# A change to a kernel

A Trainium2 kernel in raw Bass. Each change is traced through the code before it is run; then its result is given, and at the end why.

## The inputs

From the reference program:

~~~python
D_MODEL = 1024
BATCH = 1
SEQ = 1024
DEPTH = 1
N_MEM = 256
D_MIX = D_MODEL
D_A = D_MIX // 4
D_B = D_MIX // 4
D_C = D_MIX // 2
H_A = 4
H_B = 4
H_C = 4
DH_A = D_A // H_A
DH_B = D_B // H_B
DH_C = D_C // H_C
CHUNK = 128
CONV_B = 31
CONV_C = 4
CONV_F = 3
N_XHEADS = 4
DH_X = D_MODEL // N_XHEADS
D_FF = ((8 * D_MODEL // 3 + 255) // 256) * 256
D_IN = 2 * D_A + 2 * D_B + 2 * D_C + 2 * H_C
RMS_EPS = 1e-6
LN_EPS = 1e-5
CHUNK_2 = 64
D_MIX_2 = D_MODEL
SWA_HEAD_DIM = 64
SWA_HEADS = (D_MIX_2 // 2) // SWA_HEAD_DIM
SWA_KV_HEADS = 2
SWA_WIDTH = SWA_HEADS * SWA_HEAD_DIM
SWA_KV_WIDTH = SWA_KV_HEADS * SWA_HEAD_DIM
WINDOW = 128
WINDOW_CHUNKS = WINDOW // CHUNK_2
HGRN_HEAD_DIM = 128
HGRN_WIDTH = D_MIX_2 - SWA_WIDTH
HGRN_HEADS = HGRN_WIDTH // HGRN_HEAD_DIM
IN_SIZES = (SWA_WIDTH, SWA_KV_WIDTH, SWA_KV_WIDTH,
            HGRN_WIDTH, HGRN_WIDTH, HGRN_WIDTH, HGRN_WIDTH)
D_IN_2 = sum(IN_SIZES)
IN_SPLITS = [int(v) for v in np.cumsum(IN_SIZES)[:-1]]
def setup_inputs(seed=0):
    out = dict(first_inputs(seed))
    for name, value in second_inputs(seed + 1).items():
        if name != "x":
            out[name + "_2"] = value
    return out
def setup_inputs(seed=0):
    import zlib
    import numpy as np
    out = dict(_drawn_inputs(seed))
    spreads = {}
    factors = {'b_igate': 42.587,
     'ln_a_g': 8.0,
     'ln_a_b': 8.0,
     'conv_b_b': 2.668,
     'gn_b_g': 5.74,
     'gn_b_b': 4.96,
     'conv_c_b': 2.8,
     'hn_c_g': 5.831,
     'skip_c': 8.0,
     'norm_x_g': 8.0,
     'norm_mem_g': 8.0,
     'norm_ffn_g': 3.353,
     'conv_f_b': 4.245,
     'sinks_2': 64.0,
     'hgrn_lb_2': 6.256}
    for name, (base, spread) in spreads.items():
        noise = np.random.default_rng([zlib.crc32(name.encode()), seed]).standard_normal(out[name].shape)
        drawn = base * np.exp(spread * noise) if base else spread * noise
        out[name] = __import__('jax').numpy.asarray(drawn.astype(out[name].dtype))
    for name, factor in factors.items():
        out[name] = (out[name] * factor).astype(out[name].dtype)
    return out
~~~

## The kernel

This version passes the check below. Parts that the changes do not touch are left out, as marked.

~~~python
from contextlib import ExitStack
import numpy as np
import concourse.bass as bass
from concourse import mybir
F32 = mybir.dt.float32
F32R = mybir.dt.float32r
U32 = mybir.dt.uint32
ACT = mybir.ActivationFunctionType
ALU = mybir.AluOpType
AX = mybir.AxisListType.X
P = 128
T = 1024
D = 1024
KT = D // P
HALF = 512
# ... lines 16 to 18 left out
FT = 22
FC = FT // 2
# ... lines 21 to 29 left out
BLOCK0, PROD0 = {}, {}
_b = _p = 0
for _name, _nb, _np_ in STAGES:
    BLOCK0[_name], PROD0[_name] = _b, _p
# ... lines 34 to 39 left out
COL = {}
_c = 0
for _name, _n in COLS:
    COL[_name] = _c
    _c += _n
NCOLS = _c
CONSTS = [("ident", 128), ("ones", 128), ("blk", 128), ("ml_mask", 128), ("swa_rest", 256),
          ("swa_first", 256), ("hg_mask", 128), ("hg_reset", 512), ("sel", 512)]
CST = {}
_c = 0
for _name, _n in CONSTS:
    CST[_name] = _c
# ... lines 52 to 58 stand in the diff
STD0 = {"mix": (0, 0), "hn": (3, 4)}
FF0 = {"ffn1": 0, "ffn2": FT}
class Chain:
    def __init__(self, eng, sem):
        self.eng, self.sem, self.n, self.turn = eng, sem, 0, 0
    def link(self, ins):
        ins.then_inc(self.sem, 1)
        self.n += 1
        self.eng.wait_ge(self.sem, self.turn + self.n)
# ... lines 68 to 72 left out
def program(nc, ap):
    ctx = ExitStack()
    with ctx:
        semaphores = {}
        def s(name):
            if name not in semaphores:
                semaphores[name] = ctx.enter_context(nc.semaphore(name))
            return semaphores[name]
        def norm(what, name, n, per=KT):
            return s(what), per * NORMS.index(name) + n
        def operand_count(what, name, n):
            if name in ("m1", "m2"):
                return s("mem_lo"), KT * (name == "m2") + n
            return s(what), KT * OPERANDS.index(name) + n
        arena_cols = 53200
        ctx.enter_context(nc.sbuf_tensor("arena", [P, arena_cols], F32))
# ... lines 89 to 91 left out
        def place(name, shape, dt=F32, over=None, offset=0):
            size = -(-int(np.prod(shape[1:])) // 8) * 8
            if over is None:
                start = used[0]
                used[0] += size
            else:
                start = place_of[over] + offset
            place_of[name] = start
            assert used[0] <= arena_cols, used
            return nc.alloc_sbuf_tensor_at(name, shape, dt, offset=first_byte + 4 * start)
        act_hi = place("act_hi", [P, KT, T], F32R)
        act_lo = place("act_lo", [P, KT, T], F32R)
        w_raw = place("w_raw", [P, 2, KT * P])
        w_hi = place("w_hi", [P, 2, KT * P], F32R)
        w_lo = place("w_lo", [P, 2, KT * P], F32R)
        W = place("work", [P, FT, T])
        TMP = place("tmp", [P, 4, T])
        rstd = place("rstd", [P, T])
        cst = place("cst", [P, NKEPT])
        phase = place("phase", [P, 512])
# ... lines 112 to 117 stand in the diff
        m_lo = place("m_lo", [P, KT, MEM], F32R, over="work", offset=18 * T)
        hi_as_f32 = act_hi[:, :, :].bitcast(F32)
        lo_free = place("lo_free", [P, 4, T], over="act_lo", offset=4 * T)
        hi_free = place("hi_free", [P, 4, T], over="act_hi", offset=4 * T)
        G = ctx.enter_context(nc.psum_tensor("products", [P, 2, T], F32))
        N = ctx.enter_context(nc.psum_tensor("others", [P, 2, T], F32))
# ... lines 124 to 129 left out
        def col(name, k):
            return cols[:, COL[name] + k:COL[name] + k + 1]
# ... lines 132 to 138 left out
        sq = [TMP[:, 0, :], TMP[:, 1, :]]
        ssum, root = TMP[:, 2, :], TMP[:, 3, :]
        ident, ones, blk = const("ident"), const("ones"), const("blk")
# ... lines 142 to 154 left out
        ff_slots = [G[:, 0, :], G[:, 1, :], N[:, 1, :], N[:, 0, :]]
# ... lines 156 to 160 left out
        def hg(names):
            out = []
            for name in names.split():
                n = hg_names.index(name)
                v = (tflat[:, 512 * n:512 * n + 512] if n < 8 else
                     hi_free[:, n // 2 - 3, 512 * (n % 2):512 * (n % 2) + 512] if n < 12 else
                     rstd[:, 512 * (n - 12):512 * (n - 11)] if n < 14 else hi_free[:, 3, 512:1024])
                out.append(heads(v))
            return out
        sw_q = hi_free[:, 0, 0:512].rearrange("p (k t) -> p k t", k=4)
        sw_kv = hi_free[:, 0, 512:1024].rearrange("p (a t) -> p a t", a=2)
# ... lines 172 to 177 stand in the diff
        gm_tokens = hi_free[:, 2:4, :].rearrange("p a t -> p (a t)")
        block = ctx.enter_context(nc.Block())
        @block.sync
        def _(sp):
            def load(b, slot):
                sp.dma_start(w_raw[:, slot, :], ap["wstream"][b]).then_inc(s(f"weights_loaded{slot}"), 16)
            load(0, 0)
            load(1, 1)
            with sp.Fori(2, NBLOCKS - 1, 2) as b:
                for slot in range(2):
                    sp.wait_ge(s("weights_split"), b + slot - 1)
# ... lines 189 to 193 left out
        def _(pool):
# ... lines 195 to 197 left out
            def split(b, turn, slot, low_only=False):
                if low_only:
                    pool.wait_ge(s("kv_high"), low_only(b) + 1)
                else:
                    pool.wait_ge(s(f"weights_loaded{slot}"), 16 * (turn + 1))
                    if not isinstance(b, int) or b >= 2:
                        pool.wait_ge(s("product_quarters"), 4 * (b - 1))
                    pool.tensor_tensor(w_hi[:, slot, :], w_raw[:, slot, :], zeros, ALU.add)\
                        .then_inc(s("weights_high"), 1)
                    pool.wait_ge(s("weights_high"), b + (1 - made_elsewhere[0]))
                pool.tensor_tensor(w_lo[:, slot, :], w_raw[:, slot, :], w_hi[:, slot, :].bitcast(F32),
                                   ALU.subtract).then_inc(s("weights_split"), 1)
            made_elsewhere = [0]
            def relay(first, end, count0):
                pool.wait_ge(s("weights_split"), first)
# ... lines 213 to 216 left out
            def split_blocks(first, end, low_only=False):
                with pool.Fori(0, (end - first) // 2) as i:
                    for j in range(2):
                        split(i * 2 + (first + j), i + (first + j) // 2, (first + j) % 2, low_only)
                if (end - first) % 2:
                    split(end - 1, (end - 1) // 2, (end - 1) % 2, low_only)
                if low_only:
                    made_elsewhere[0] += end - first
            split(0, 0, 0)
# ... lines 226 to 232 stand in the diff
            for k in range(KT):
                pool.wait_ge(s("px_y"), k + 1)
                pool.tensor_tensor(W[:, k, :], W[:, k, :], W[:, 8 + k, :], ALU.add).then_inc(s("px_h"), 1)
            split_blocks(BLOCK0["ffn2"] + 2, NBLOCKS)
            for k in range(1, KT, 2):
                pool.wait_ge(s("pf_y"), k + 1)
                pool.tensor_tensor(W[:, k, :], W[:, k, :], W[:, 8 + k, :], ALU.add).then_inc(s("pf_h_odd"), 1)
        @block.tensor
        def _(pe):
            def room(p):
                if not isinstance(p, int) or p >= 2:
                    pe.wait_ge(s("evacuated"), p - 1)
            def ff_room(p):
                pe.wait_ge(s("evacuated"), p - 3)
            def project(b, p, ws, out, hi, lo, width=T, ready=None, beside=None, slots=2):
                pe.wait_ge(s("weights_split"), b + 1)
                if slots == 2:
                    room(p)
                else:
                    ff_room(p)
                n = min(width, HALF)
                for k in range(KT):
                    if ready:
                        pe.wait_ge(*(ready(k) if callable(ready) else operand_count("operand_lo", ready, k + 1)))
                    w = slice(k * P, (k + 1) * P)
                    for h in range(width // n):
                        c = slice(h * n, (h + 1) * n)
                        for i, (a, x) in enumerate(((w_hi, hi), (w_hi, lo), (w_lo, hi))):
                            last = pe.matmul(out[:, c], a[:, ws, w], x[:, k, c],
                                             start=(k == 0 and i == 0), stop=(k == KT - 1 and i == 2))
                    if beside:
                        beside(k)
                last.then_inc(s("product_quarters"), 4)
            def square_sum(name, k):
                pe.wait_ge(*norm("squares", name, k + 1))
                for h in range(2):
                    c = slice(h * HALF, (h + 1) * HALF)
                    last = pe.matmul(N[:, 0, c], ones, sq[k % 2][:, c], start=(k == 0), stop=(k == KT - 1))
                last.then_inc(s("squares_summed"), 1)
                if k == KT - 1:
                    pe.wait_ge(*norm("squares_summed", name, KT))
                    pe.sem_inc(s("token_sums"), 1)
            def gemm(name, n, ready, hi=act_hi, lo=act_lo, width=T, after_two=None, beside=None):
                b, p = BLOCK0[name], PROD0[name]
                peel = 2 + n % 2
                for j in range(peel):
                    project(b + j, p + j, (b + j) % 2, G[:, (p + j) % 2, :], hi, lo, width, ready if j == 0 else None,
                            beside if j == 0 else None)
                    if j == 1 and after_two:
                        after_two()
                with pe.Fori(peel, n, 2) as i:
                    for j in range(2):
                        project(i + (b + j), i + (p + j), (b + peel + j) % 2, G[:, (p + peel + j) % 2, :], hi, lo, width)
            def value_gemm(name):
                b, p = BLOCK0[name], PROD0[name]
                for g in range(2):
                    ps = (p + g) % 2
                    room(p + g)
                    for q in range(4):
# ... lines 292 to 301 left out
                        last.then_inc(s("product_quarters"), 4)
            def token_sums(name):
                pe.wait_ge(*norm("squares_summed", name, KT))
# ... lines 305 to 308 left out
            def norm_sums(name):
                return lambda: token_sums(name)
            def standardize(name, jobs, ready):
# ... lines 312 to 320 left out
                first = 0
                for n, (m, _, tiles) in enumerate(jobs):
                    pe.wait_ge(s("std_sq"), done + first + len(tiles))
# ... lines 324 to 435 left out
            def ffn(name):
# ... lines 437 to 445 left out
                def down(b, p, par, c):
                    for j in range(2):
                        pe.wait_ge(s("weights_split"), b + (j + 1))
                        for o in range(4):
# ... lines 450 to 460 left out
                            last.then_inc(s("product_quarters"), 1)
# ... lines 462 to 469 left out
            def mixer2():
                Q1, K1, K2, vs, AT, vtok, k2tok, S, *Q2 = hg("Q1 K1 K2 vs AT vtok k2tok S Q20 Q21")
                pe.wait_ge(s("evacuated"), PROD0["out2"])
# ... lines 473 to 535 left out
                        turn_hgrn(c + 1)
                scores(0)
                turn_values()
                turn_hgrn(0)
                chunk(0, 0)
                with pe.Fori(0, NCH // 2 - 1) as i:
# ... lines 542 to 547 stand in the diff
                                          [(s("cb_done"), 2), (s("evacuated"), PROD0["out1"])]])
            gmlp()
            mlstm()
            pe.wait_ge(s("ml_kept"), NCH + 1)
            standardize("hn", hn_jobs, [[(s("ml_h"), NCH + 1)]] * 4)
            pe.wait_ge(s("std_root"), STD0["hn"][0] + 1)
            gemm("out1", 8, lambda k: (s("y1_lo"), max(4, k + 1)), after_two=memory_sums("1"))
            def attention(x):
                gemm("k" + x, 8, "m" + x, m_hi, m_lo, MEM)
                value_gemm("v" + x)
                gemm("q" + x, 8, "q" + x, after_two=norm_sums("q" + x))
                cross(x)
                pe.wait_ge(s("xa_o_lo"), NCH + 1 + XA0[x])
# ... lines 561 to 568 stand in the diff
            pe.wait_ge(s("hg_squares"), NCH)
            for n in range(4):
                for h in range(2):
                    c = slice(h * HALF, (h + 1) * HALF)
                    last = pe.matmul(std_slots[n][:, c], ones, W[:, 16 + n, c], start=True, stop=True)
                last.then_inc(s("hr_sums"), 1)
# ... lines 575 to 582 left out
        def _(act):
            chain = Chain(act, s("act_chain"))
            def apart():
                act.wait_ge(s("consts"), 32)
            def squares(name, src, ready, before_last=None):
                for k in range(KT):
                    if k == KT - 1 and before_last:
                        before_last()
                    act.wait_ge(*ready(k))
                    if k >= 2:
                        act.wait_ge(*norm("squares_summed", name, k - 1))
                    act.activation(sq[k % 2], src(k), ACT.Square).then_inc(s("squares"), 1)
            def roots(name):
                act.wait_ge(*norm("token_sums", name, 1, 1))
                chain.link(act.activation(root, N[:, 0, :], ACT.Ln, bias=epsc[:, 0:1], scale=1.0 / D))
                act.activation(rstd[:, :], root, ACT.Exp, scale=-0.5).then_inc(s("roots"), 1)
            def weights_high(x, n):
                b = BLOCK0["k" + x] + n
                act.wait_ge(s(f"weights_loaded{b % 2}"), 16 * (b // 2 + 1))
                act.wait_ge(s("product_quarters"), 4 * (b - 1))
                act.activation(w_hi[:, b % 2, :], w_raw[:, b % 2, :], ACT.Copy).then_inc(s("kv_high"), 1)
            def split_high(name, src, gain, ready=None, beside=None):
                for k in range(KT):
# ... lines 606 to 609 left out
                    act.activation(act_hi[:, k, :], src(k), ACT.Identity, scale=col(gain, k)).then_inc(s("operand_hi"), 1)
            def standardize(name, jobs):
                job0, done = STD0[name]
                for t in range(sum(len(tiles) for _, _, tiles in jobs)):
                    act.wait_ge(s("std_centred"), done + t + 1)
                    tile = [tile for _, _, tiles in jobs for tile in tiles][t]
                    act.activation(hi_free[:, t, :], tile, ACT.Square).then_inc(s("std_sq"), 1)
# ... lines 617 to 619 left out
                for n in range(len(jobs)):
                    act.activation(lo_free[:, n, :], lo_free[:, n, :], ACT.Exp, scale=-0.5).then_inc(s("std_root"), 1)
            def load(dst, src, name):
                act.dma_start(dst, src).then_inc(s(name), 16)
# ... lines 624 to 635 left out
            for k in range(KT):
                act.wait_ge(s(f"x_in{k}"), 16)
                act.activation(act_hi[:, k, :], W[:, k, :], ACT.Identity, scale=col("mix1", k)).then_inc(s("operand_hi"), 1)
                if k >= 2:
                    act.wait_ge(*norm("squares_summed", "z1", k - 1))
                act.activation(sq[k % 2], W[:, k, :], ACT.Square).then_inc(s("squares"), 1)
# ... lines 642 to 647 left out
            act.activation(rowE[0:NH, :], rowE[0:NH, :], ACT.Ln, bias=1.0).then_inc(s("row_log"), 1)
            for n in range(2):
                act.wait_ge(s("evacuated"), E0 + 4 + n)
# ... lines 651 to 654 left out
            for n in range(4):
                act.wait_ge(s("evacuated"), E0 + 10 + n)
# ... lines 657 to 707 left out
            for n in range(4):
                act.wait_ge(s("ml_y"), n + 1)
                act.activation(act_hi[:, 4 + n, :], W[:, 4 + n, :], ACT.Copy).then_inc(s("y1_hi"), 1)
            act.wait_ge(s("y1_lo"), 8)
            def memory(x):
                mem = flat[:, 20 * T:22 * T]
                act.wait_ge(s(x + "_mem_in"), 16)
                act.activation(flat[:, 12 * T:14 * T], mem, ACT.Square).then_inc(s(x + "_mem_sq"), 1)
                act.wait_ge(s(x + "_mem_sums"), 1)
                chain.link(act.activation(W[:, 14, 0:MEM], N[:, 1, 0:MEM], ACT.Ln, bias=epsc[:, 0:1], scale=1.0 / D))
                act.activation(W[:, 14, 0:MEM], W[:, 14, 0:MEM], ACT.Exp, scale=-0.5).then_inc(s(x + "_mem_root"), 1)
                act.wait_ge(s(x + "_mem_scaled"), 1)
                for k in range(KT):
                    act.activation(m_hi[:, k, :], mem[:, k * MEM:(k + 1) * MEM], ACT.Identity, scale=col("mem" + x, k))\
                       .then_inc(s(x + "_mem_hi"), 1)
            def cross(x):
# ... lines 724 to 727 left out
                def stage(c, slot):
                    act.activation(qs[slot], queries_c[:, :, c, :], ACT.Copy).then_inc(s("xa_q_staged"), 1)
# ... lines 730 to 736 left out
                def chunk(c, slot, ahead=3):
                    act.wait_ge(s("xa_turned"), c + 1 + XA0[x])
                    act.activation(pT, N[:, 1, :], ACT.Copy).then_inc(s("xa_pT"), 1)
# ... lines 740 to 747 left out
                act.wait_ge(s("evacuated"), PROD0["xo" + x])
# ... lines 749 to 757 left out
            def ffn(name, two_tile_function):
                def hidden(c):
# ... lines 760 to 764 left out
                    if not isinstance(c, int):
                        act.wait_ge(q, c * 24 + 4 * (BLOCK0[name] + 4))
                    elif c:
                        act.wait_ge(q, 24 * c + 4 * (BLOCK0[name] + 4))
                    for j in range(2):
                        act.wait_ge(s("ff_hidden"), 2 * c + j + 1 + FF0[name])
# ... lines 771 to 774 left out
            ev = lambda name: (lambda k: (s("evacuated"), PROD0[name] + k + 1))
            h_tile = lambda k: W[:, k, :]
            y_tile = lambda k: W[:, 8 + k, :]
# ... lines 778 to 781 left out
            squares("q1", h_tile, ev("out1"), lambda: weights_high("1", 0))
            split_high("q1", h_tile, "x1", lambda k: (s("evacuated"), PROD0["k1"]), lambda k: weights_high("1", k) if k else None)
            for n in range(KT, 2 * KT):
                weights_high("1", n)
            roots("q1")
            cross("1")
            squares("ffn1", h_tile, ev("xo1"))
# ... lines 789 to 807 stand in the diff
                    act.activation(W[:, n, :], W[:, n, :], ACT.Sigmoid if 4 <= n < 8 else ACT.Silu)\
                       .then_inc(s("z2_act"), 1)
                if n == 7:
                    act.wait_ge(s("lb_diff"), 1)
                    act.activation(small[:, 48:52], small[:, 48:52], ACT.Exp).then_inc(s("lb_exp"), 1)
            act.wait_ge(s("evacuated"), PROD0["out2"])
# ... lines 814 to 820 left out
            def logs(c):
# ... lines 822 to 824 left out
                act.activation(lf, Wc[:, 4:8, c, :], ACT.Ln).then_inc(s("hg_log"), 1)
                act.activation(vs, Wc[:, 8:12, c, :], ACT.Copy).then_inc(s("hg_v"), 1)
            def exponentials(c, odd):
                act.wait_ge(s("hg_d"), 2 * c + 1)
                act.activation(E1, D1, ACT.Exp).then_inc(s("hg_exp"), 1)
                act.activation(E1n, D1, ACT.Exp, scale=-1.0).then_inc(s("hg_exp"), 1)
                act.activation(Eb[odd], b_, ACT.Exp).then_inc(s("hg_exp"), 1)
                act.wait_ge(s("hg_d"), 2 * c + 2)
                act.activation(K2, K2, ACT.Exp).then_inc(s("hg_exp"), 1)
            def mixer2(c, odd, ahead=True):
                act.wait_ge(s("sw_v_turned"), c + 1)
                act.activation(sw_v, Gf[:, 3 * HALF:3 * HALF + 256], ACT.Copy).then_inc(s("sw_v"), 1)
# ... lines 837 to 839 left out
                for g in range(2):
                    act.wait_ge(s("sw_negmax"), 2 * c + (g + 1))
                    for n in range(4 * g, 4 * g + 4):
                        act.activation(sw_pr[:, n * 256:(n + 1) * 256], sw_pr[:, n * 256:(n + 1) * 256], ACT.Exp,
                                       bias=small[:, 8 + n:9 + n], accum_out=small[:, 16 + n:17 + n])
# ... lines 845 to 859 left out
                act.activation(Wc[:, 16:20, c, :], Wc[:, 0:4, c, :], ACT.Square).then_inc(s("hg_squares"), 1)
# ... lines 861 to 872 left out
            def hgrn_root(n):
                act.activation(W[:, 16 + n, :], W[:, 16 + n, :], ACT.Exp, scale=-0.5).then_inc(s("hr_root"), 1)
            hgrn_root(0)
            for n in range(4):
                if n < 3:
                    hgrn_root(n + 1)
# ... lines 879 to 885 stand in the diff
                squares(name, y_tile, src_done, before_last)
                roots(name)
                for k in range(KT):
                    if beside:
                        beside(k)
                    act.wait_ge(s(name + "_h"), k + 1)
                    act.activation(act_hi[:, k, :], W[:, k, :], ACT.Identity, scale=col(gain, k)).then_inc(s("operand_hi"), 1)
                    if k >= 2:
# ... lines 894 to 900 stand in the diff
            roots("q2")
            cross("2")
            post("px", "ffn2", "ffn2", ev("xo2"))
            roots("ffn2")
            ffn("ffn2", ACT.Silu)
            squares("pf", y_tile, lambda k: (s("evacuated"), PROD0["ffn2"] + 12 * FC - KT + k + 1))
# ... lines 907 to 912 left out
        def _(dve):
            chain = Chain(dve, s("dve_chain"))
            link = chain.link
            def product(name, j, width=None):
                dve.wait_ge(s("product_quarters"), 4 * (j + (BLOCK0[name] + 1)) if not isinstance(j, int) else
                            4 * (BLOCK0[name] + 1 + j))
            def slot(name, j):
                return G[:, (PROD0[name] + j) % 2, :]
            def sums(name, k):
                dve.wait_ge(*norm("squares", name, k + 1))
                if k:
                    dve.wait_ge(*norm("squares_summed", name, k))
                    dve.tensor_tensor(ssum, ssum, sq[k % 2], ALU.add).then_inc(s("squares_summed"), 1)
                else:
                    dve.tensor_copy(ssum, sq[0]).then_inc(s("squares_summed"), 1)
            def have_rstd(name):
                dve.wait_ge(*norm("roots", name, 1, 1))
            def split_low(name, k, src, gain):
                dve.wait_ge(*operand_count("operand_hi", name, k + 1))
                dve.scalar_tensor_tensor(act_lo[:, k, :], src(k), col(gain, k), hi_as_f32[:, k, :], ALU.mult,
                                         ALU.subtract).then_inc(s("operand_lo"), 1)
            def low(name, k, tile, hi_count):
                dve.wait_ge(s(name + "_hi"), hi_count)
                dve.tensor_tensor(act_lo[:, k, :], tile, hi_as_f32[:, k, :], ALU.subtract).then_inc(s(name + "_lo"), 1)
# ... lines 937 to 950 left out
                    ins = dve.scalar_tensor_tensor(tile, tile, gain, lo_free[:, n, :], ALU.mult, ALU.mult)
                ins.then_inc(s("std_scaled"), 1)
            h_tile = lambda k: W[:, k, :]
            y_tile = lambda k: W[:, 8 + k, :]
            for free in ("ml_kept", "ml_h", "xa_o_lo", "sw_o_lo", "hg_kept", "hg_S"):
                dve.sem_inc(s(free), 1)
# ... lines 957 to 962 stand in the diff
            def evacuate(j, dst):
                product("z1", j)
                dve.tensor_tensor(dst, slot("z1", j), rstd[:, :], ALU.mult).then_inc(s("evacuated"), 1)
            def conv(acc, x, weight, bias, taps, lo, hi):
                for n in range(lo, hi):
# ... lines 968 to 979 left out
            dve.tensor_tensor(rowA, slot("z1", 0), rstd[:, :], ALU.mult).then_inc(s("evacuated"), 1)
            dve.wait_ge(s("evacuated"), 1)
# ... lines 982 to 1014 left out
            dve.wait_ge(s("evacuated"), 9)
# ... lines 1016 to 1100 left out
            def memory(x):
                mem = flat[:, 20 * T:22 * T]
                dve.wait_ge(s(x + "_mem_root"), 1)
                m3 = mem.rearrange("p (k m) -> p k m", m=MEM)
                dve.tensor_tensor(m3, m3, W[:, 14:15, 0:MEM].to_broadcast([P, KT, MEM]), ALU.mult)\
                   .then_inc(s(x + "_mem_scaled"), 1)
                dve.wait_ge(s(x + "_mem_scaled"), 1)
                for k in range(KT):
                    dve.wait_ge(s(x + "_mem_hi"), k + 1)
                    dve.scalar_tensor_tensor(m_lo[:, k, :], m3[:, k, :], col("mem" + x, k), m_hi[:, k, :].bitcast(F32),
                                             ALU.mult, ALU.subtract).then_inc(s("mem_lo"), 1)
# ... lines 1112 to 1131 left out
            def query_tiles(x):
                with dve.Fori(0, KT // 2) as n:
                    for j in range(2):
                        product("q" + x, n * 2 + j)
                        dve.scalar_tensor_tensor(queries[:, n * 2 + j, :], slot("q" + x, j), float(D // NH) ** -0.5,
                                                 rstd[:, :], ALU.mult, ALU.mult).then_inc(s("evacuated"), 1)
            def cross(x):
# ... lines 1139 to 1151 left out
                def low_part(c):
                    dve.wait_ge(s("xa_o_hi"), c + 1 + XA0[x])
                    dve.tensor_tensor(loc[:, :, c, :], G[:, 0, :].rearrange("p (k t) -> p k t", k=KT), hicf[:, :, c, :],
                                      ALU.subtract).then_inc(s("xa_o_lo"), 1)
# ... lines 1156 to 1168 left out
            def ffn(name, target, conv_tiles):
                cf = cols[:, COL["cf"]:COL["cf"] + 4 * FT].rearrange("p (c j) -> p c j", j=8)
                def hidden(c):
                    static = isinstance(c, int)
                    for j in range(4):
                        dve.wait_ge(s("product_quarters"), 24 * c + 4 * (BLOCK0[name] + 1 + j) if static
                                    else c * 24 + 4 * (BLOCK0[name] - 1 + j))
                        dve.tensor_tensor(TMP[:, j, :], ff_slots[j], rstd[:, :], ALU.mult).then_inc(s("evacuated"), 1)
                        if j < 2:
                            dve.wait_ge(s("evacuated"), c * 12 + (PROD0[name] + j + 1) if static
# ... lines 1179 to 1188 left out
                    for j in range(2):
                        dve.wait_ge(s("evacuated"), c * 12 + (PROD0[name] + j + 3) if static
                                    else c * 12 + (PROD0[name] + j - 5))
                        dve.wait_ge(s("ff_gate"), 2 * c + j + 1 + FF0[name])
                        dve.tensor_tensor(W[:, 16 + j, :], W[:, 16 + j, :], TMP[:, 2 + j, :], ALU.mult)\
                           .then_inc(s("ff_hidden"), 1)
# ... lines 1195 to 1199 left out
                def add_down(c):
                    for o in range(KT):
                        first = 4 * (BLOCK0[name] + 8) + o + 1
                        dve.wait_ge(s("product_quarters"), c * 24 + (first - 24))
                        dve.tensor_tensor(target(o), target(o), ff_slots[o % 4], ALU.add).then_inc(s("evacuated"), 1)
# ... lines 1205 to 1212 left out
                if conv_tiles:
                    chain.leave(FC - 1)
            def last_down(name, target, norm):
                for o in range(KT):
                    dve.wait_ge(s("product_quarters"), 4 * (BLOCK0[name] + 6 * FC - 2) + o + 1)
                    dve.tensor_tensor(target(o), target(o), ff_slots[o % 4], ALU.add).then_inc(s("evacuated"), 1)
# ... lines 1219 to 1225 stand in the diff
                        dve.wait_ge(*loaded(j))
                    if add:
                        ins = dve.tensor_tensor(target(j), target(j), slot(name, j), ALU.add)
                    else:
                        ins = dve.tensor_copy(target(j), slot(name, j))
# ... lines 1231 to 1236 stand in the diff
            def operand(name, gain):
                for k in range(KT):
                    split_low(name, k, h_tile, gain)
                have_rstd(name)
            to_tiles("out1", "q1", h_tile, True, lambda j: (s(f"x_in{j}"), 32), lambda: memory("1"))
            for k in range(KT):
                weights_low("1", k)
                split_low("q1", k, h_tile, "x1")
                if k > 1:
                    key("1", k - 2)
            last_keys_and_values("1")
            have_rstd("q1")
            query_tiles("1")
            cross("1")
# ... lines 1251 to 1269 stand in the diff
                    dve.sem_inc(s("lb_diff"), 1)
                    dve.wait_ge(s("lb_exp"), 1)
                    link(dve.tensor_scalar(small[:, 48:52], small[:, 48:52], 1.0, None, ALU.add))
                    link(dve.reciprocal(small[:, 48:52], small[:, 48:52]))
                    link(dve.tensor_scalar(small[:, 52:56], small[:, 48:52], -1.0, 1.0, ALU.mult, ALU.add))
# ... lines 1275 to 1277 left out
                if 8 < j <= 12:
                    n = j - 9
                    dve.wait_ge(s("z2_act"), 4 + n + 1)
                    dve.tensor_scalar(W[:, 4 + n, :], W[:, 4 + n, :], small[:, 52 + n:53 + n], small[:, 48 + n:49 + n],
                                      ALU.mult, ALU.add).then_inc(s("hg_f"), 1)
# ... lines 1283 to 1288 left out
            dve.wait_ge(s("evacuated"), PROD0["out2"])
# ... lines 1290 to 1295 left out
            def attention_low(c):
                dve.wait_ge(s("sw_o_hi"), c + 1)
                dve.tensor_tensor(loc[:, 0:4, c, :], Gb[0], hicf[:, 0:4, c, :], ALU.subtract).then_inc(s("sw_o_lo"), 1)
# ... lines 1299 to 1306 left out
            def weighted(c, odd):
                q_, f_ = Wc[:, 0:4, c, :], Wc[:, 4:8, c, :]
                dve.wait_ge(s("hg_exp"), 4 * c + 4)
                dve.scalar_tensor_tensor(K2, f_, 1.0, K2, ALU.subtract, ALU.mult, reverse0=True).then_inc(s("hg_qk"), 1)
                dve.scalar_tensor_tensor(Q1, q_, qscale, Q1, ALU.mult, ALU.mult).then_inc(s("hg_qk"), 1)
                dve.scalar_tensor_tensor(K1, f_, 1.0, K1, ALU.subtract, ALU.mult, reverse0=True).then_inc(s("hg_qk"), 1)
# ... lines 1313 to 1324 left out
            def mixer2(c, odd, ahead=True):
                first = isinstance(c, int) and c == 0
# ... lines 1327 to 1381 left out
            def post(name, nxt, post_gain, gain, loaded=None, beside=None):
                have_rstd(name)
                for k in range(KT):
                    if loaded:
                        dve.wait_ge(*loaded(k))
                    link(dve.scalar_tensor_tensor(root, W[:, 8 + k, :], col(post_gain, k), rstd[:, :], ALU.mult, ALU.mult))
                    dve.tensor_tensor(W[:, k, :], W[:, k, :], root, ALU.add).then_inc(s(name + "_h"), 1)
                    dve.wait_ge(s(name + "_h"), k + 1)
                    if beside:
                        beside(k)
                    if nxt and k:
                        split_low(nxt, k - 1, h_tile, gain)
                        sums(nxt, k - 1)
# ... lines 1395 to 1402 stand in the diff
            query_tiles("2")
            cross("2")
            to_tiles("xo2", "px", y_tile, False)
            have_rstd("px")
            for k in range(KT):
                normalised("px", k, "post_x")
                if k > 1:
                    dve.wait_ge(s("px_h"), k - 1)
                    split_low("ffn2", k - 2, h_tile, "ffn2")
            for k in (KT - 2, KT - 1):
                dve.wait_ge(s("px_h"), k + 1)
                split_low("ffn2", k, h_tile, "ffn2")
            have_rstd("ffn2")
            link(dve.memset(W[:, 8:16, :], 0.0))
            ffn("ffn2", y_tile, False)
            last_down("ffn2", y_tile, "pf")
            have_rstd("pf")
            for k in range(KT):
                normalised("pf", k, "post_ffn")
                if k % 2 == 0:
                    dve.wait_ge(s("pf_y"), k + 1)
                    dve.tensor_tensor(W[:, k, :], W[:, k, :], W[:, 8 + k, :], ALU.add).then_inc(s("pf_h"), 1)
# ... lines 1425 to 1459 left out
def kernel(**inputs):
# ... lines 1461 to 1468 left out
    z1 = np.concatenate([gates, w_in[:, 512:1024], w_in[:, 1024:1536], w_in[:, 0:512], w_in[:, 1536:2048]], 1)
    w2 = v["w_in_2"]
    pair = [64 * h + d for n in range(4) for h in (n, 4 + n) for d in range(64)]
    z2 = np.concatenate([w2[:, 768:2816], w2[:, 0:512][:, pair], w2[:, 512:768]], 1)
# ... lines 1473 to 1509 left out
    ap["parked"] = nc.dram_tensor("parked", (P, KT, T), F32, kind="Internal").ap()
# ... lines 1511 to 1513 left out
~~~

## The check

Each version is built for the chip and then run in the instruction-level simulator with its race detector on. The run must end, and the outputs must be finite and agree with the reference within bounds. A version can fail by a data race, a semaphore race, a deadlock, NaN or inf, wrong values, a read of memory that it has not written, or a refusal by the build. The simulator fills memory that was never written with NaN and refuses most reads of bytes that still belong to an earlier tile.

## Change 1, to the kernel above

~~~diff
--- before.py
+++ after.py
@@ -52,7 +52,7 @@
     _c += _n
 NCONST = _c
 NKEPT = CST["hg_reset"]
-NORMS = ["z1", "q1", "ffn1", "final", "z2", "pm", "q2", "px", "ffn2", "pf"]
+NORMS = ["z1", "q1", "ffn1", "pm", "q2", "px", "ffn2", "pf"]
 OPERANDS = ["z1", "q1", "ffn1", "z2", "q2", "ffn2"]
 KV0 = {"1": 0, "2": 2 * KT}
 XA0 = {"1": 0, "2": NCH}
@@ -112,6 +112,7 @@
         cols = place("cols", [P, NCOLS])
         small = place("small", [P, 64])
         epsc = place("epsc", [P, 2])
+        fold = place("fold", [P, 16])
         g_hi = place("g_hi", [P, 2, T], F32R, over="work", offset=18 * T)
         g_lo = place("g_lo", [P, 2, T], F32R, over="work", offset=20 * T)
         m_hi = place("m_hi", [P, KT, MEM], F32R, over="work", offset=16 * T)
@@ -172,6 +173,9 @@
         sw_v = hi_free[:, 3, 0:256]
         sw_pT = lo_free[:, 0:2, :].rearrange("p a t -> p (a t)")
         sw_pr = lo_free[:, 2:4, :].rearrange("p a t -> p (a t)")
+        parked_scale = nc.dram_tensor("parked_scale", (P, T), F32, kind="Internal").ap()
+        fin_sq = lambda k: W[:, 8 + k, :]
+        z2_scale, fin_sum2, fin_sum1 = TMP[:, 0, :], TMP[:, 1, :], TMP[:, 2, :]
         std_slots = [N[:, 0, :], N[:, 1, :], G[:, 0, :], G[:, 1, :]]
         mix_jobs = [(ones, 256, [W[:, 10, :], W[:, 11, :]]), (blk, 64, [W[:, 2, :]]), (blk, 64, [W[:, 3, :]])]
         hn_jobs = [(ones, P, [W[:, 4 + n, :]]) for n in range(4)]
@@ -226,7 +230,18 @@
             split(1, 0, 1)
             split_blocks(2, BLOCK0["k1"])
             relay(BLOCK0["k1"], BLOCK0["q1"], 0)
-            split_blocks(BLOCK0["q1"], BLOCK0["k2"])
+            split_blocks(BLOCK0["q1"], BLOCK0["z2"])
+            def add_squares(first, end):
+                for k in range(first, end):
+                    pool.wait_ge(s("fin_squares"), k + 1)
+                    if k > 1:
+                        pool.wait_ge(s("fin_sum1"), k - 1)
+                    pool.tensor_tensor(fin_sum1, fin_sq(0) if k == 1 else fin_sum1, fin_sq(k), ALU.add).then_inc(s("fin_sum1"), 1)
+            pool.wait_ge(s("ff_hidden"), 2 * FC)
+            add_squares(1, 4)
+            split(BLOCK0["z2"], BLOCK0["z2"] // 2, BLOCK0["z2"] % 2)
+            add_squares(4, KT)
+            split_blocks(BLOCK0["z2"] + 1, BLOCK0["k2"])
             split_blocks(BLOCK0["k2"], BLOCK0["v2"], lambda b: b - (BLOCK0["k2"] - KV0["2"]))
             relay(BLOCK0["v2"], BLOCK0["q2"], 2 * KT)
             split_blocks(BLOCK0["q2"], BLOCK0["ffn2"] + 2)
@@ -542,6 +557,31 @@
                     for n in (1, 2):
                         chunk(i * 2 + n, n % 2)
                 chunk(NCH - 1, 1, False)
+            def total(out, tile):
+                for h in range(2):
+                    c = slice(h * HALF, (h + 1) * HALF)
+                    last = pe.matmul(out[:, c], ones, tile[:, c], start=True, stop=True)
+                last.then_inc(s("fin_totals"), 1)
+            def z2():
+                b, p = BLOCK0["z2"], PROD0["z2"]
+                def tile(j, at=0, first=False):
+                    project(b + j + at, p + j + at, (b + j) % 2, ff_slots[j % 4], act_hi, act_lo, T, "z2" if first else None, None, 4)
+                tile(0, 0, True)
+                pe.wait_ge(s("fin_sum1"), KT - 1)
+                pe.wait_ge(s("evacuated"), p)
+                total(N[:, 0, :], fin_sum1)
+                tile(1)
+                pe.wait_ge(s("fin_sum2"), KT)
+                total(N[:, 1, :], fin_sum2)
+                pe.wait_ge(s("fin_scaled"), 1)
+                tile(2)
+                pe.wait_ge(s("fin_roots"), 1)
+                tile(3)
+                with pe.Fori(0, 16, 4) as i:
+                    for j in range(4, 8):
+                        tile(j, i)
+                tile(20)
+                tile(21)
             pe.wait_ge(s("consts"), 32)
             gemm("z1", 17, "z1", beside=lambda k: square_sum("z1", k))
             standardize("mix", mix_jobs, [[(s("gelus"), 4)], [(s("cb_done"), 1)],
@@ -561,8 +601,7 @@
                 gemm("xo" + x, 8, None)
             attention("1")
             ffn("ffn1")
-            norm_sums("final")()
-            gemm("z2", 22, "z2", beside=lambda k: square_sum("z2", k))
+            z2()
             mixer2()
             pe.wait_ge(s("sw_o_lo"), NCH + 1)
             pe.wait_ge(s("hg_kept"), NCH + 1)
@@ -789,19 +828,21 @@
             split_high("ffn1", h_tile, "ffn1", lambda k: (s("evacuated"), PROD0["ffn1"]))
             roots("ffn1")
             ffn("ffn1", ACT.Gelu)
-            last_tile = lambda k: (s("evacuated"), PROD0["z2"] - KT + k + 1)
-            squares("final", h_tile, last_tile)
-            roots("final")
+            act.wait_ge(s("fold"), 2)
+            for k in range(KT):
+                act.wait_ge(s("evacuated"), PROD0["z2"] - KT + k + 1)
+                act.activation(act_hi[:, k, :], W[:, k, :], ACT.Identity, scale=fold[:, k:k + 1]).then_inc(s("operand_hi"), 1)
+                act.activation(fin_sq(k), W[:, k, :], ACT.Square).then_inc(s("fin_squares"), 1)
+                load(ap["parked"][:, k, :], W[:, k, :], "parked")
             load(phase[:, :], ap["consts"][:, CST["hg_reset"]:CST["hg_reset"] + 512], "phase2_in")
-            for k in range(KT):
-                act.wait_ge(s("h_final"), k + 1)
-                act.activation(act_hi[:, k, :], W[:, k, :], ACT.Identity, scale=col("mix2", k)).then_inc(s("operand_hi"), 1)
-                if k >= 2:
-                    act.wait_ge(*norm("squares_summed", "z2", k - 1))
-                act.activation(sq[k % 2], W[:, k, :], ACT.Square).then_inc(s("squares"), 1)
-                act.wait_ge(*norm("squares", "z2", k + 1))
-                load(ap["parked"][:, k, :], W[:, k, :], "parked")
-            roots("z2")
+            act.wait_ge(s("fin_totals"), 1)
+            chain.link(act.activation(root, N[:, 0, :], ACT.Ln, bias=epsc[:, 0:1], scale=1.0 / D))
+            act.activation(rstd[:, :], root, ACT.Exp, scale=-0.5).then_inc(s("fin_roots"), 1)
+            act.wait_ge(s("fin_roots"), 1)
+            load(parked_scale, rstd[:, :], "parked")
+            act.wait_ge(s("fin_scaled"), 1)
+            chain.link(act.activation(z2_scale, z2_scale, ACT.Ln, bias=epsc[:, 0:1], scale=1.0 / D))
+            act.activation(z2_scale, z2_scale, ACT.Exp, scale=-0.5).then_inc(s("fin_roots"), 1)
             for n in range(22):
                 if n < 4 or 12 <= n < 16 or 4 <= n < 8:
                     act.wait_ge(s("evacuated"), PROD0["z2"] + n + 1)
@@ -879,7 +920,8 @@
                 act.wait_ge(s("hr_y"), n + 1)
                 act.activation(act_hi[:, 4 + n, :], W[:, n, :], ACT.Copy).then_inc(s("y2_hi"), 1)
             act.wait_ge(s("y2_lo"), 4)
-            act.wait_ge(s("parked"), 16 * KT)
+            act.wait_ge(s("parked"), 16 * (KT + 1))
+            load(rstd[:, :], parked_scale, "scale_in")
             for k in range(KT):
                 load(W[:, k, :], ap["parked"][:, k, :], f"x_in{k}")
             def post(name, nxt, gain, src_done, before_last=None, beside=None):
@@ -894,7 +936,10 @@
                         act.wait_ge(*norm("squares_summed", nxt, k - 1))
                     act.activation(sq[k % 2], W[:, k, :], ACT.Square).then_inc(s("squares"), 1)
             memory("2")
-            post("pm", "q2", "x2", ev("out2"), lambda: weights_high("2", 0),
+            def before_last_square():
+                act.wait_ge(s("x2_ready"), KT)
+                weights_high("2", 0)
+            post("pm", "q2", "x2", ev("out2"), before_last_square,
                  lambda k: weights_high("2", k) if k else None)
             for n in range(KT, 2 * KT):
                 weights_high("2", n)
@@ -957,6 +1002,9 @@
             dve.memset(epsc[:, 0:1], RMS_EPS).then_inc(s("eps"), 1)
             dve.memset(epsc[:, 1:2], LN_EPS).then_inc(s("eps"), 1)
             dve.wait_ge(s("consts"), 32)
+            final_cols = cols[:, COL["final"]:COL["final"] + KT]
+            dve.tensor_tensor(fold[:, 0:KT], final_cols, cols[:, COL["mix2"]:COL["mix2"] + KT], ALU.mult).then_inc(s("fold"), 1)
+            dve.tensor_tensor(fold[:, KT:2 * KT], final_cols, final_cols, ALU.mult).then_inc(s("fold"), 1)
             for k in range(KT):
                 split_low("z1", k, h_tile, "mix1")
             have_rstd("z1")
@@ -1219,7 +1267,12 @@
                     if o:
                         sums(norm, o - 1)
                 sums(norm, KT - 1)
-            def to_tiles(name, norm, target, add, loaded=None, beside=None):
+            def residual(k):
+                dve.wait_ge(s("scale_in"), 16)
+                dve.wait_ge(s(f"x_in{k}"), 48)
+                dve.scalar_tensor_tensor(W[:, k, :], W[:, k, :], col("final", k), rstd[:, :], ALU.mult, ALU.mult)\
+                   .then_inc(s("x2_ready"), 1)
+            def to_tiles(name, norm, target, add, loaded=None, beside=None, each=None):
                 for j in range(KT):
                     product(name, j)
                     if loaded:
@@ -1231,6 +1284,8 @@
                     ins.then_inc(s("evacuated"), 1)
                     if j == 1 and beside:
                         beside()
+                    if each:
+                        each(j)
                     if j:
                         sums(norm, j - 1)
                 sums(norm, KT - 1)
@@ -1251,19 +1306,35 @@
             to_tiles("xo1", "ffn1", h_tile, True)
             operand("ffn1", "ffn1")
             ffn("ffn1", h_tile, True)
-            last_down("ffn1", h_tile, "final")
-            have_rstd("final")
+            def z2_low(k):
+                dve.wait_ge(*operand_count("operand_hi", "z2", k + 1))
+                dve.scalar_tensor_tensor(act_lo[:, k, :], W[:, k, :], fold[:, k:k + 1], hi_as_f32[:, k, :], ALU.mult,
+                                         ALU.subtract).then_inc(s("operand_lo"), 1)
+            dve.wait_ge(s("fold"), 2)
+            for o in range(KT):
+                dve.wait_ge(s("product_quarters"), 4 * (BLOCK0["z2"] - 2) + o + 1)
+                dve.tensor_tensor(W[:, o, :], W[:, o, :], ff_slots[o % 4], ALU.add).then_inc(s("evacuated"), 1)
+                if o:
+                    z2_low(o - 1)
+            z2_low(KT - 1)
             for k in range(KT):
-                dve.scalar_tensor_tensor(W[:, k, :], W[:, k, :], col("final", k), rstd[:, :], ALU.mult, ALU.mult)\
-                   .then_inc(s("h_final"), 1)
+                dve.wait_ge(s("fin_squares"), k + 1)
                 if k:
-                    split_low("z2", k - 1, h_tile, "mix2")
-            split_low("z2", KT - 1, h_tile, "mix2")
-            have_rstd("z2")
-            dve.wait_ge(s("parked"), 16 * KT)
+                    dve.wait_ge(s("fin_sum2"), k)
+                    dve.scalar_tensor_tensor(fin_sum2, fin_sq(k), fold[:, KT + k:KT + k + 1], fin_sum2, ALU.mult, ALU.add)\
+                       .then_inc(s("fin_sum2"), 1)
+                else:
+                    dve.tensor_scalar(fin_sum2, fin_sq(0), fold[:, KT:KT + 1], None, ALU.mult).then_inc(s("fin_sum2"), 1)
+            dve.wait_ge(s("fin_roots"), 1)
+            link(dve.tensor_tensor(z2_scale, rstd[:, :], rstd[:, :], ALU.mult))
+            dve.wait_ge(s("fin_totals"), 2)
+            dve.tensor_tensor(z2_scale, z2_scale, N[:, 1, :], ALU.mult).then_inc(s("fin_scaled"), 1)
+            dve.wait_ge(s("fin_roots"), 2)
+            link(dve.tensor_tensor(z2_scale, z2_scale, rstd[:, :], ALU.mult))
+            dve.wait_ge(s("parked"), 16 * (KT + 1))
             for j in range(22):
                 product("z2", j)
-                dve.tensor_tensor(W[:, j, :], slot("z2", j), rstd[:, :], ALU.mult).then_inc(s("evacuated"), 1)
+                dve.tensor_tensor(W[:, j, :], ff_slots[j % 4], z2_scale, ALU.mult).then_inc(s("evacuated"), 1)
                 if j == 8:
                     lb = cols[:, COL["lb"]:COL["lb"] + 8]
                     link(dve.tensor_tensor(small[:, 48:52], lb[:, 4:8], lb[:, 0:4], ALU.subtract))
@@ -1395,8 +1466,8 @@
                 if nxt:
                     split_low(nxt, KT - 1, h_tile, gain)
                     sums(nxt, KT - 1)
-            to_tiles("out2", "pm", y_tile, False, None, lambda: memory("2"))
-            post("pm", "q2", "post_mix", "x2", lambda k: (s(f"x_in{k}"), 48),
+            to_tiles("out2", "pm", y_tile, False, None, lambda: memory("2"), residual)
+            post("pm", "q2", "post_mix", "x2", lambda k: (s("x2_ready"), k + 1),
                  lambda k: key("2", k - 2) if k > 1 else None)
             last_keys_and_values("2")
             have_rstd("q2")
~~~

### Trace

1. Hunks in order.
- NORMS loses "final" and "z2", which shifts the bases of `squares`, `squares_summed`, `token_sums` and `roots`.
- `fold` [P,16] joins the arena.
- DRAM `parked_scale` is added. Aliases: fin_sq = W 8..15, z2_scale = TMP0, fin_sum2 = TMP1, fin_sum1 = TMP2.
- Pool: `add_squares` is placed around the split of the first z2 block.
- PE: `total` and `z2()` use four slots (G0, G1, N1, N0) in place of the gemm with two.
- ACT: scaled `act_hi`, squares, parking, two roots; later a reload of rstd and a wait on `x2_ready`.
- DVE: `fold` products, `residual`, new last down, fin_sum2, z2_scale, z2 evacuation, out2 with `each`.

2. Algebra. Let r1 = rsqrt(mean h² + eps). The old path formed x = h·final·r1, then the operand x·mix2 and the scale r2 = rsqrt(mean x² + eps). The new operand is h·(final·mix2). fin_sum2 = Σ final²h²; z2_scale first holds r1², then r1²·ΣN1. `Ln` with scale 1/D and bias eps, then `Exp` at -0.5, gives r2. A last multiply by rstd gives r1·r2. This matches, eps included.

3. Norm counts. Is each removed increment matched by a removed wait? For pm the index is now 3, so `squares` starts at 24. Producers before it are z1, q1 and ffn1, 8 each, because the new squares count on `fin_squares`. `squares_summed` also stands at 24: the ffn1 `last_down` sums and the PE `square_sum` for z2 are gone. `token_sums` and `roots` stand at 3, with pm needing 4. Consistent. OPERANDS keeps "z2" at 24, with eight increments each of hi and lo.

4. `fold`. It is written after `dve.wait_ge(s("consts"), 32)`, two increments. ACT and DVE both wait `fold` 2 before reading. fold[:,0:8] = final·mix2 and fold[:,8:16] = final², read as KT+k. The indices fit.

5. Last down of ffn1. DVE o=0 waits `4*(BLOCK0["z2"]-2)+1`, the value the old `last_down` gave if ffn1 has 66 blocks. It then adds into W0 and increments `evacuated`. ACT k=0 waits PROD0["z2"]-7, writes act_hi[0], the square W8 and the parking DMA. DVE o=1 evacuates and then `z2_low(0)` waits `operand_hi` 25. For o=7, z2_low(6) and z2_low(7) follow the same way. ACT needs only `evacuated`, so no cycle. Could act_hi or act_lo still be read by the up products? The down products follow those on PE, and ACT has seen a down tile evacuated. Closed.

6. Pool sums into TMP2. The FFN multiply reads `TMP[:, 2 + j, :]` and increments `ff_hidden`; the last c=10, j=1 makes 22 = 2*FC, which Pool awaits. k=1 waits fin_squares 2 and writes W8+W9. k=2 waits fin_squares 3 and fin_sum1 1. k=4 waits 5 and 3; k=7 waits 8 and 6. Seven increments meet PE's `KT - 1`. Both operands lie in SBUF, which Pool may use.

7. Can Pool stall the weights for ffn1? `split_blocks(BLOCK0["q1"], BLOCK0["z2"])` has finished every ffn1 block first, so all eight squares become reachable. Block z2 is split after three sums and z2+1 after seven. For z2+1 the wait is product_quarters 4·z2, met when ffn1 ends. Turn b//2 and slot b%2 stay right for an odd start: i + (first+j)//2 with (first+j)%2. PE tile 0 needs only block z2. No cycle.

8. PE slots. Tile 0 goes to G0 with `evacuated` ≥ p-3, so down tile 4 (production p-4) is out. Before `total(N[:,0,:])` PE waits evacuated ≥ p, so N0 and N1 are both free. Tile 1 goes to G1. `total(N[:,1,:])` waits fin_sum2 8. Tile 2 writes N1 after `fin_scaled`, which follows DVE's read of N1. Tile 3 writes N0 after fin_roots 1, which follows ACT's read of N0. Tile 4 waits p+1, so tile 0 is evacuated from G0. Fori i=0,4,8,12 with j=4..7 covers 4..19; 20 and 21 follow, on G0 and G1. DVE reads `ff_slots[j % 4]`, the same map. Weight slot (b+j)%2 survives an addition of multiples of four. The ACT and DVE reads fall in banks other than those PE is writing, so no bank conflict.

9. `b + j + at` puts an integer before a loop expression. Printed code has `2 * c + j + 1` with dynamic c, showing a reflected multiply but not a reflected add. The builder's class is not printed; no fault can be rested on it.

10. Scalar chain. ACT waits fin_totals 1, reads N0, links root, and writes rstd. Prior rstd readers are the DVE hidden tiles, all before the last evacuations. DVE waits fin_roots 1, links r1², waits fin_totals 2, and increments fin_scaled. ACT waits it, links Ln, then Exp makes fin_roots 2. DVE waits 2 and links the product before use. PE needs nothing from the z2 evacuations before tile 4. The circle is open.

11. TMP0, TMP1 and TMP3 were FFN scratch; every printed access precedes the evacuations that ACT waits on. fin_sum2 is guarded by its own count k before each in-place update. What stood in W 8..15 is in left-out lines; DVE's printed writes of ffn1 come before the awaited evacuation.

12. Overwriting W. The z2 evacuations start after `parked` 144: eight tiles plus the rstd park, issued only after `fin_roots` 1. Pool's reads of W 8..15 reach DVE through fin_sum1, PE's total and fin_roots. The same 144 protects rstd from mixer2's scratch. No partial DMA count is used, as the Trainium skill's DMA page demands of completion semaphores.

13. Reload. ACT waits y2_lo 4 and parked 144, then loads rstd from `parked_scale`. Is rstd still hg scratch 12 and 13? Chunks are over before the hr stage, and y2_lo 4 comes after that; the printed hr lines do not use rstd. Left-out lines remain unseen. No other printed instruction writes rstd before roots("pm").

14. `residual(k)` waits scale_in 16 and x_in{k} 48 (16, 32, 48 over three loads). It writes h·final·r1, the old h_final. DVE j=0: evacuate, residual. j=7: evacuate, residual(7), sums(6). ACT's square 7 waits x2_ready 8; sums(6) needs only squares through tile 6, and residual(7) precedes it anyway. No deadlock. roots("pm") overwrites rstd only after that wait, so the overwrite follows all residual reads. `post` waits x2_ready k+1 before adding to W[k], which orders the same-engine read.

15. Space: the listed tiles with `fold` total 51928 words plus NCOLS; growth is 16 words inside an arena of fixed size. NCOLS cannot be formed, and the growth is small. New semaphores number nine, one goes; the total is not visible.

16. Weighing: no printed line fails. The riskiest access is the DMA into rstd beside its scratch use and the later root; `act.wait_ge(s("y2_lo"), 4)` and `act.wait_ge(s("x2_ready"), KT)` close its two ends. Remaining risk is in unseen scratch uses and the reflected add. The forecast is a pass.

Verdict before the run: it passes the check (chance of passing: 84 in 100).

### Result

The version passed the check. It also gave the right result on a Trainium2 chip.

## Why change 1 passed

A near version deadlocked:

~~~text
DeadlockException: Deadlock detected!
simulate(): machine quiescent with 43 timeline(s) still parked — deadlock:
  core 0 I-258: parked on SemWait { wait: SyncWait { sync_type: semaphore, id: 105, ant_name: Some("product_quarters"), wait_mode: sem_ge_reg, wait_value: None, wait_reg: Some("Pool_tmp_255") }, receive_overhead_ns: 35 }
  core 0 I-3797: parked on SemWait { wait: SyncWait { sync_type: semaphore, id: 120, ant_name: Some("evacuated"), wait_mode: sem_ge_reg, wait_value: None, wait_reg: Some("PE_tmp_3794") }, receive_overhead_ns: 29 }
~~~

From that version to this one:

~~~diff
--- before.py
+++ after.py
@@ -937,6 +937,8 @@
                     act.activation(sq[k % 2], W[:, k, :], ACT.Square).then_inc(s("squares"), 1)
             memory("2")
-            act.wait_ge(s("x2_ready"), KT)
-            post("pm", "q2", "x2", ev("out2"), lambda: weights_high("2", 0),
+            def before_last_square():
+                act.wait_ge(s("x2_ready"), KT)
+                weights_high("2", 0)
+            post("pm", "q2", "x2", ev("out2"), before_last_square,
                  lambda k: weights_high("2", k) if k else None)
             for n in range(KT, 2 * KT):
~~~

The change could most easily have broken where `out2` meets the reload. `roots("pm")` overwrites the `rstd` that every `residual(k)` reads, so ACT waits for `x2_ready` 8 first. The rule, from the code: that wait must not precede squares which DVE needs to reach its eighth `residual`.

In `to_tiles`, DVE runs `each(j)` and then `sums(norm, j - 1)`, and `sums` waits for square j-1. Here `before_last_square` holds only square 7. Squares 0 to 6 need just `ev("out2")` and earlier sums. At j=7 DVE issues `residual(7)` before `sums(6)`, so `x2_ready` reaches 8 and ACT goes on.

The near version put `act.wait_ge(s("x2_ready"), KT)` before `post`. DVE then did `residual(0)` and `residual(1)` and stopped in `sums("pm", 0)` on `squares` 25, with `x2_ready` at 2. `evacuated` stayed at PROD0["out2"]+2, while PE's fifth `out2` product needs PROD0["out2"]+3. That is likely the printed park on `evacuated` (I-3797). Pool's park on `product_quarters` (I-258) is likely its split loop behind PE. The two printed lines do not name the ACT and DVE waits; the differing lines show the ACT wait, and the DVE wait is read from `to_tiles` and `sums`.

The trace in hindsight. The forecast was right. Step 14 decided it: `x2_ready` 8 is reached at j=7, "residual(7) precedes it anyway", and ACT's square 7 alone waits for it. It did not spell out that the same wait placed before square 0 would stop DVE at j=1.

The recounts hold: `squares` base 24, `operand_hi` 25, `parked` 144, nine new semaphores, 51928 words plus NCOLS.

The result settles the reflected add of step 9, the arena space and semaphore total of step 15, and, for this run, the scratch uses in left-out lines on which steps 11 and 13 leaned.

To carry over. When a wait for all of another engine's per-tile results is added to protect a buffer, run that engine's tile loop by hand and check that none of its turns needs something the waiting engine issues only after the wait.
